# A change to a kernel

A Trainium2 kernel in raw Bass. Each change is traced through the code before it is run; then its result is given, and at the end why.

## The inputs

From the reference program:

~~~python
D_MODEL = 1024
BATCH = 1
SEQ = 512
DEPTH = 2
PLE_DIM = 256
FOX_HEADS = 8
FOX_HEAD_DIM = 64
FOX_WIDTH = FOX_HEADS * FOX_HEAD_DIM
HG_HEADS = 4
HG_KEY_DIM = 128
HG_VAL_DIM = 128
HG_WIDTH = HG_HEADS * HG_VAL_DIM
MIX_WIDTH = FOX_WIDTH + HG_WIDTH
IN_COLS = 3 * FOX_WIDTH + FOX_HEADS + 4 * HG_WIDTH
QUERY_BLOCK = 128
HG_CHUNK = 32
PEER_HEADS = 8
PEER_N_KEYS = 128
PEER_N_EXPERTS = PEER_N_KEYS * PEER_N_KEYS
PEER_QUERY_DIM = 256
PEER_HALF_DIM = PEER_QUERY_DIM // 2
PEER_TOPK = 16
PEER_TOKEN_BLOCK = 128
DEEPNORM_ALPHA = (2 * DEPTH) ** 0.25
DEEPNORM_BETA = (8 * DEPTH) ** -0.25
LN_EPS = 1e-5
RMS_EPS = 1e-6
MASK_VALUE = -1e30
LB_FLOOR = 1e-30
kernel_name = 'hybrid_fox_hgrn2_peer_deepnorm'
_drawn_inputs = setup_inputs
def setup_inputs(seed: int = 0) -> dict:
    key = jax.random.key(seed)
    ks = jax.random.split(key, 24)
    def nrm(k, shape, std):
        return std * jax.random.normal(k, shape, jnp.float32)
    beta = DEEPNORM_BETA
    col_scale = jnp.concatenate([
        jnp.ones((2 * FOX_WIDTH,), jnp.float32),
        jnp.full((FOX_WIDTH,), beta, jnp.float32),
        jnp.ones((FOX_HEADS + 2 * HG_WIDTH,), jnp.float32),
        jnp.full((HG_WIDTH,), beta, jnp.float32),
        jnp.ones((HG_WIDTH,), jnp.float32)])
    return {
        'x': nrm(ks[0], (BATCH, SEQ, D_MODEL), 1.0),
        'p': nrm(ks[1], (DEPTH, BATCH, SEQ, PLE_DIM), 1.0),
        'emb_ln_g': 1.0 + nrm(ks[2], (D_MODEL,), 0.02),
        'emb_ln_b': nrm(ks[3], (D_MODEL,), 0.02),
        'w_in': nrm(ks[4], (DEPTH, D_MODEL, IN_COLS), D_MODEL ** -0.5) * col_scale,
        'fox_fb': 1.0 + nrm(ks[5], (DEPTH, FOX_HEADS), 0.5),
        'fox_norm_g': 1.0 + nrm(ks[6], (DEPTH, FOX_WIDTH), 0.02),
        'hg_lb_logits': nrm(ks[7], (DEPTH, HG_HEADS * HG_KEY_DIM), 0.5),
        'hg_norm_g': 1.0 + nrm(ks[8], (DEPTH, HG_WIDTH), 0.02),
        'w_out': nrm(ks[9], (DEPTH, MIX_WIDTH, D_MODEL), beta * MIX_WIDTH ** -0.5),
        'ln1_g': 1.0 + nrm(ks[10], (DEPTH, D_MODEL), 0.02),
        'ln1_b': nrm(ks[11], (DEPTH, D_MODEL), 0.02),
        'peer_wq': nrm(ks[12], (DEPTH, D_MODEL, PEER_HEADS * PEER_QUERY_DIM), D_MODEL ** -0.5),
        'peer_keys': nrm(ks[13], (DEPTH, PEER_HEADS, 2, PEER_N_KEYS, PEER_HALF_DIM), PEER_HALF_DIM ** -0.5),
        'peer_u': nrm(ks[14], (DEPTH, PEER_N_EXPERTS, D_MODEL), D_MODEL ** -0.5),
        'peer_v': nrm(ks[15], (DEPTH, PEER_N_EXPERTS, D_MODEL), beta * PEER_HEADS ** -0.5),
        'ple_gate_w': nrm(ks[16], (DEPTH, D_MODEL, D_MODEL), D_MODEL ** -0.5),
        'ple_w': nrm(ks[17], (DEPTH, PLE_DIM, D_MODEL), beta * PLE_DIM ** -0.5),
        'ln2_g': 1.0 + nrm(ks[18], (DEPTH, D_MODEL), 0.02),
        'ln2_b': nrm(ks[19], (DEPTH, D_MODEL), 0.02),
    }
def setup_inputs(seed=0):
    import zlib
    import numpy as np
    out = dict(_drawn_inputs(seed))
    spreads = {}
    factors = {'fox_norm_g': 5.213, 'hg_norm_g': 7.826}
    for name, (base, spread) in spreads.items():
        noise = np.random.default_rng([zlib.crc32(name.encode()), seed]).standard_normal(out[name].shape)
        drawn = base * np.exp(spread * noise) if base else spread * noise
        out[name] = __import__('jax').numpy.asarray(drawn.astype(out[name].dtype))
    for name, factor in factors.items():
        out[name] = (out[name] * factor).astype(out[name].dtype)
    return out
~~~

## The kernel

This version passes the check below. Parts that the changes do not touch are left out, as marked.

~~~python
from contextlib import ExitStack
import concourse.bass as bass
from concourse import mybir
P = 128
T = 512
D = 1024
NT = T // P
NC = D // P
FH, FD = 8, 64
FW = FH * FD
HH, HD = 4, 128
HW = HH * HD
IN_COLS = 3 * FW + FH + 4 * HW
PH, NK, TOPK = 8, 128, 16
# ... lines 15 to 17 left out
BANKS = 8
PANEL = 512
KC = NC // 2
RING = 4
GROUP = 4
UPANELS = NK // GROUP
CHUNK = 4
TB = P // 4
DT = T - P
BLOCKS = DT // TB
PAIR = 2
# ... lines 29 to 37 left out
ADDED = [min(SLOTS, max(0, (tile_ - LATE_DOTS) * SLOTS // (NK - 1 - GROUP - LATE_DOTS))) for tile_ in range(NK)]
UBUF, VBUF = 5, 8
URING, VRING = 3, 4
ABANKS, GBANKS, IOTA_BANK = (4, 5, 0), (1, 2), 3
SIGMOID_BANKS = (0, 1, 2, 4, 5)
PLE_BANKS = (1, 2, 0, 5, 3, 6, 4, 7)
WSLOTS = 4
TILE_SLOTS = 4
LEVELS = 8
# ... lines 47 to 60 left out
class Signal:
    def __init__(self, sem, per_layer, before=0):
        self.sem, self.per_layer, self.before, self.made = sem, per_layer, before, 0
def build(nc, x, pT, emb_g, emb_b, w_in, fox_fb, fox_g, lbl, hg_g, w_out, ln1_g, ln1_b,
# ... lines 65 to 68 left out
    act_dram = nc.dram_tensor("act_scratch", (DEPTH, UPANELS, P, GROUP * DT), F32).ap()
# ... lines 70 to 81 left out
    S_OUT = 2 + 2 * KC * 7
    with ExitStack() as ctx:
# ... lines 84 to 86 left out
        def sig(name, per_layer, before=0):
            s = Signal(ctx.enter_context(nc.semaphore(name)), per_layer, before)
            names.append((name, s))
            return s
        ps = ctx.enter_context(nc.psum_tensor("ps", [P, BANKS, 512], F32))
        h = sb("h", [P, NT, D])
        with ExitStack() as shared:
            hT_hi, hT_lo = (shared.enter_context(nc.sbuf_tensor(n, [P, NC, T], F32R)) for n in ("hT_hi", "hT_lo"))
# ... lines 95 to 103 left out
        with ExitStack() as shared:
            u_hi, u_lo = (half(n, URING * D)[:].rearrange("p (b c n) -> p b c n", b=URING, c=NC)
                          for n in ("u_hi", "u_lo"))
        with ExitStack() as shared:
            half("below_w", 8192)
            w_hi, w_lo = (half(n, GROUP * DT)[:].rearrange("p (g t) -> p g t", g=GROUP) for n in ("w_hi", "w_lo"))
# ... lines 110 to 128 left out
        biases_s = sb("biases_s", [P, 1 + 2 * DEPTH, NC])
# ... lines 130 to 162 left out
        gact = part(6144, GROUP, DT)
# ... lines 164 to 174 left out
        def wact(q):
            return part((23552, 0, 3072, 20480)[q % WSLOTS] if q else 6144, GROUP, DT)
        def gin(q):
            return part((6144, 1536, 4608, 22016)[q % WSLOTS] if q else 20480, BLOCKS, GROUP, TB)
# ... lines 179 to 182 left out
        u_rows_in = [part(24576, D), lng[:, 0, :], lng[:, 1, :], ng[:].rearrange("p a d -> p (a d)"),
                     pTs[:].rearrange("p a t -> p (a t)")]
        v_rows_in = [rows_mem[:, k, :] for k in range(VBUF)]
        def zed_pieces(hd):
            if hd % 2:
                return [rows_mem[:, 0:2, :].rearrange("p a (l t) -> p (a l) t", t=T),
                        rows_mem[:, 2:4, :].rearrange("p a (l t) -> p (a l) t", t=T)[:, 0:3]]
            return [lng[:].rearrange("p a (l t) -> p (a l) t", t=T),
                    pTs[:], part(6144, 1, T)]
        def zed(hd, lev):
# ... lines 193 to 198 stand in the diff
        ple_gate = lng[:].rearrange("p a (b n) -> p (a b) n", n=512)
        cand_s = work[:, 0:PH * CAND].rearrange("p (h c) -> p h c", c=CAND)
        cand_i = work[:, 400:400 + PH * CAND].rearrange("p (h c) -> p h c", c=CAND)
        pick = work[:, 800:800 + TOPK * CAND].rearrange("p (k c) -> p k c", c=CAND)
        exp_u = work[:, 1600:1856].bitcast(U32).rearrange("p (a s) -> p a s", a=2)
        top_u = work[:, 1856:1920].bitcast(U32).rearrange("p (a k) -> p a k", k=TOPK)
        probs = work[:, 0:1024].rearrange("p (a n) -> p a n", a=2)
        probsT = work[:, 1024:2048].rearrange("p (a n) -> p a n", a=2)
        AT = rows_mem[:, 4, 0:4 * P].rearrange("p (a g n) -> p a g n", a=2, n=P)
        ffw = work[0:FH, 0:3 * T].rearrange("p (a t) -> p a t", a=3)
# ... lines 209 to 264 left out
        turned = sig("turned", 3 * NC)
        hT_hi_ready = sig("hT_hi_ready", 3 * NC)
        hT_lo_ready = sig("hT_lo_ready", 3 * NC)
# ... lines 268 to 271 left out
        products = sig("products", 3 * (len(MIXER_PANELS) + len(GATE_PANELS)))
# ... lines 273 to 282 left out
        hdec_ready = sig("hdec_ready", 1)
        qk_ready = sig("qk_ready", 12)
        v_ready = sig("v_ready", 8)
        hg_sig = sig("hg_sig", NT)
        silu_ready = sig("silu_ready", NT)
        NS = FH * NT
        scored = sig("scored", NS)
        nmax_ready = sig("nmax_ready", NS)
        probs_ready = sig("probs_ready", NS)
        probs_turned = sig("probs_turned", NS)
        probsT_ready = sig("probsT_ready", NS)
# ... lines 294 to 300 stand in the diff
        gains_read = sig("gains_read", 1)
        squares = sig("squares", 1 + NH)
        a_done = sig("a_done", NH)
        at_ready = sig("at_ready", MASKED * NH)
        o_done = sig("o_done", HH * NT)
        o_out = sig("o_out", HH * NT)
        kd_turned = sig("kd_turned", HH * (NT - 1))
        kdT_ready = sig("kdT_ready", HH * (NT - 1))
        u_done = sig("u_done", HH * (NT - 1))
        state_ready = sig("state_ready", HH * (NT - 1))
        mix_ready = sig("mix_ready", 2)
# ... lines 312 to 344 left out
        w_first = sig("w_first", GROUP)
# ... lines 346 to 350 left out
        w_lo_ready = sig("w_lo_ready", NK)
        y_done = sig("y_done", NK)
        y_tile = sig("y_tile", 2)
        y_added = sig("y_added", 7)
# ... lines 355 to 364 left out
        class Program:
# ... lines 366 to 369 left out
            def mark(self, ins, s, n=1):
                ins.then_inc(s.sem, n)
                s.made += n
                return s.made - self.layer * s.per_layer
            def link(self, ins, s):
                self.need(s, self.mark(ins, s))
        def product(pr, n):
            if n % 4 < 3:
                pr.need(products, n // 4 * 3 + n % 4 + 1)
            else:
                pr.need(ring_used, 2 + 2 * KC * (n // 4 + 1))
        def a_bank(j):
            return ps[:, ABANKS[j % 3], :]
        def g_bank(k):
            return ps[:, GBANKS[k % 2], :]
# ... lines 385 to 391 stand in the diff
        G_T3 = 16
        G_Q = G_T3 + NC
        Q_AT, S_AT = (0, 4, 12, 20), (8, 16, 24, 28)
        def bank(g):
            return ps[:, g % BANKS, :]
        def head_tile(s):
            return 2 * (s // (2 * NT)) + s % 2, s // 2 % NT
        def fox_s_bank(s):
            return ps[:, (0, 5)[s % 2], :]
        fox_t_bank, fox_o_bank = ps[:, 6, :], ps[:, 7, :]
# ... lines 402 to 405 left out
        def _(sp):
# ... lines 407 to 413 left out
            for layer in range(0, DEPTH):
                pr = Program(sp, layer)
                at = bass.ds(layer, 1)
                def load_panel(k):
                    dst = panel[:, k % 2]
                    if k == 0:
                        src = w_in[at, :, 3 * FW:3 * FW + P].rearrange("l (c p) n -> p (l c) n", p=P)
                        dst = dst[:, 0:NC * P].rearrange("p (c n) -> p c n", n=P)
# ... lines 422 to 460 left out
                for j in range(NK):
                    if j == 6 * TILE_SLOTS:
                        sp.wait_ge(dotted.sem, layer * dotted.per_layer + SLOTS)
                        for k, a in enumerate((ln2_g, ln2_b)):
                            pr.mark(sp.dma_start(lng[:, k, :], row(a)), ln2_in, 16)
                    if j < TILE_SLOTS:
                        sp.wait_ge(u_lo_ready.sem, layer * u_lo_ready.per_layer + NK - TILE_SLOTS + j + 1)
                    else:
                        need_v_lo(pr, j - TILE_SLOTS)
                    pr.mark(sp.dma_start(v_tile(j), v[layer, group(j // GROUP) * GROUP + j % GROUP]),
                            v_in[j % TILE_SLOTS], 16)
        @block.tensor
        def _(pe):
# ... lines 474 to 495 stand in the diff
                def next_chunk():
                    pe.wait_ge(ring_lo_ready.sem, layer * ring_lo_ready.per_layer + used[0] + 1)
                    at = (used[0] % RING) * PANEL
                    ring = ((ring_hi, ring_lo) if used[0] < S_OUT else
                            (ring3_hi, ring3_lo) if used[0] < S_WQ else (ring2_hi, ring2_lo))
                    return [w[:, at:at + PANEL] for w in ring]
                def matmul3(o, lhs, rhs, start, stop):
                    for n, (a, b_) in enumerate(((1, 0), (0, 1), (0, 0))):
                        mm = nc.tensor.matmul(o, lhs[a], rhs[b_], start=(start and n == 0), stop=(stop and n == 2))
                    return mm
                def project(bank_for, by_token, after_turn=None, tiles_last=False, halfway=None):
                    o4 = []
                    for c in range(NC - RING if tiles_last else NC):
                        if halfway is not None and c == KC - 1:
                            halfway()
                        if after_turn is not None:
                            turned_in(after_turn, c)
                        w = next_chunk()
                        for m in range(4):
                            if c == 0:
                                o4.append(bank_for(m))
                            if by_token:
                                mm = matmul3(o4[m], [x_[:, c, m * P:(m + 1) * P] for x_ in (hT_hi, hT_lo)], w,
                                             c == 0, c == NC - 1)
                            else:
                                mm = matmul3(o4[m], [x_[:, m * P:(m + 1) * P] for x_ in w],
                                             [x_[:, c, :] for x_ in (hT_hi, hT_lo)], c == 0, c == NC - 1)
                            if m == 3:
                                pr.mark(mm, ring_used)
                            elif c == NC - 1:
                                pr.mark(mm, products)
                        used[0] += 1
                    if tiles_last:
                        late = []
                        for m in range(4):
                            for c in range(NC - RING, NC):
                                if m == 0:
                                    late.append(next_chunk())
                                    used[0] += 1
                                mm = matmul3(o4[m], [x_[:, c, m * P:(m + 1) * P] for x_ in (hT_hi, hT_lo)],
                                             late[c - NC + RING], False, c == NC - 1)
                                if m == 3:
# ... lines 538 to 545 stand in the diff
                    w = next_chunk()
                    for c in range(4):
                        turned_in(0, 4 * part_ + c)
                        mm = matmul3(o, [x_[:, c * P:(c + 1) * P] for x_ in w],
                                     [x_[:, 4 * part_ + c, :] for x_ in (hT_hi, hT_lo)],
                                     part_ + c == 0, part_ == 1 and c == 3)
                    used[0] += 1
                    pr.mark(mm, ring_used)
                for k in range(7):
                    freed_by, n = [(hf_ready, 0), (qk_ready, 0), (silu_ready, 0), (v_ready, 0), (qk_ready, 4),
                                   (qk_ready, 8), (v_ready, 4)][k]
                    project(lambda m: take(G_PROJ + 1 + 4 * k + m, (freed_by, n + m + 1)), k in (2, 3, 6))
# ... lines 558 to 582 left out
                def fox_turn(s):
# ... lines 584 to 586 left out
                    for j in range(head_tile(s)[1] + 1):
                        mm = nc.tensor.transpose(fox_t_bank[:, j * P:(j + 1) * P], probs[:, s % 2, j * P:(j + 1) * P],
                                                 ident)
                    pr.mark(mm, probs_turned)
                def fox_values(s):
# ... lines 592 to 595 left out
                    for j in range(i + 1):
                        mm = nc.tensor.matmul(fox_o_bank[:, 0:FD], probsT[:, s % 2, j * P:(j + 1) * P],
                                              fv[:, j, hd * FD:(hd + 1) * FD], start=(j == 0), stop=(j == i))
                    pr.mark(mm, pv_done)
                def level_products(j):
# ... lines 601 to 607 left out
                    for lev in range(MASKED):
                        kk, qq = (level(lev), level(lev)) if lev else (kT[:, hd, toks], hqT[:, hd, toks])
                        mm = nc.tensor.matmul(level_bank(lev // 3)[:, lev % 3 * P:(lev % 3 + 1) * P], kk, qq,
# ... lines 611 to 617 left out
                    pr.mark(mm, a_done)
# ... lines 619 to 624 left out
                def hg_outputs(j):
# ... lines 626 to 635 left out
                    for g in range(2):
                        mm = nc.tensor.matmul(hg_o_bank[:, 0:HD], AT[:, j % 2, g, :], vv,
                                              start=(g == 0 and i == 0), stop=(g == 1))
                    pr.mark(mm, o_done)
# ... lines 640 to 671 left out
                for g in range(8):
# ... lines 673 to 675 left out
                    for c in range(2):
                        mm = nc.tensor.matmul(ps[:, PLE_BANKS[g], :], pT_rows[:, c, i * P:(i + 1) * P],
                                              ple_rows[:, c, half * 512:(half + 1) * 512], start=(c == 0), stop=(c == 1))
                    pr.mark(mm, pled)
                    if g == 5:
                        pe.wait_ge(mix_ready.sem, layer * mix_ready.per_layer + 1)
                        pe.wait_ge(ple_kept.sem, layer * ple_kept.per_layer + 5)
                        freed.clear()
                        turn(mix, G_T2[0], 1, chunks=range(KC))
                def turn_recurrence():
                    pe.wait_ge(mix_ready.sem, layer * mix_ready.per_layer + 2)
                    turn(mix, G_T2[1], 1, chunks=range(KC, NC))
                def out_bank(half, i):
# ... lines 689 to 691 left out
                    return take(G_OUT[half] + i, (pre1, 4 * half + i + 1))
# ... lines 693 to 696 left out
                def query_panel(k):
                    project(lambda m: take(G_Q + Q_AT[k] + m, ((pq_act, pq_dve)[m % 2], 2 * k + m // 2 + 1)), False,
                            None if k else 2)
                def key_scores(k):
                    pe.wait_ge(pq_act.sem, layer * pq_act.per_layer + 2 * k + 2)
                    pe.wait_ge(pq_dve.sem, layer * pq_dve.per_layer + 2 * k + 2)
                    for i in range(NT):
                        o = take(G_Q + S_AT[k] + i, (score_sb, NT * k + i + 1))
                        for a in range(4):
                            mm = nc.tensor.matmul(o[:, a * NK:(a + 1) * NK],
                                                  pqT[:, 4 * k + a, i * P:(i + 1) * P],
                                                  keys_s[:, 4 * k + a, :], start=True, stop=True)
                        pr.mark(mm, key_scored)
# ... lines 710 to 718 left out
                freed.clear()
                def take5(g, release):
                    assert g == len(freed), (g, len(freed))
                    if g >= 5:
                        pr.need(*freed[g - 5])
                    freed.append(release)
# ... lines 725 to 728 left out
                for j in range(NK):
# ... lines 730 to 734 left out
                    for c in range(NC):
                        mm = matmul3(a_bank(j)[:, 0:DT], [x_[:, j % URING, c, :] for x_ in (u_hi, u_lo)],
                                     [x_[:, c, P:T] for x_ in (hT_hi, hT_lo)], c == 0, c == NC - 1)
                    pr.mark(mm, a_full)
                    if j in TURNS:
# ... lines 740 to 745 left out
                        for k in range(3):
                            mm = nc.tensor.transpose(table_bank[:, k * P:(k + 1) * P], table[:, k, :], ident)
                        pr.mark(mm, table_turned)
                    if 0 <= j - FIRST_CHUNK < NG:
# ... lines 750 to 753 left out
                        if j - 1 in TURNS or j - 5 in TURNS:
                            pe.wait_ge(tab_ready.sem, layer * tab_ready.per_layer + sum(turn_ < j for turn_ in TURNS))
                        for c in range(CHUNK):
                            mm = nc.tensor.matmul(g_bank(k)[:, c * NK:(c + 1) * NK],
                                                  hot1[:, k % 2, c, :], hot2[:, k % 2, c, :], start=True, stop=True)
                        pr.mark(mm, g_full)
                pe.wait_ge(g_kept.sem, layer * g_kept.per_layer + NG)
                def second(j, i, half):
                    return matmul3(bank(2 * i + half), [x_[:, j % GROUP, i * P:(i + 1) * P] for x_ in (w_hi, w_lo)],
                                   [x_[:, j % VRING, half * 512:(half + 1) * 512] for x_ in (v_hi, v_lo)],
                                   j == 0, j == NK - 1)
                for j in range(NK - GROUP):
                    need_v_lo(pr, j)
                    pe.wait_ge(w_lo_ready.sem, layer * w_lo_ready.per_layer + j + 1)
                    for k in range(6):
                        i, half = k // 2, k % 2
                        if j == 0 and k in ABANKS:
                            pe.wait_ge(gelu_done.sem, layer * gelu_done.per_layer
# ... lines 772 to 787 stand in the diff
            for i in range(NT):
                act.wait_ge(var_ready.sem, i + 1)
                nc.scalar.activation(rstd[:, i:i + 1], rstd[:, i:i + 1], ACT.Sqrt).then_inc(root_ready.sem, 1)
                act.wait_ge(rstd_ready.sem, i + 1)
                nc.scalar.activation(h[:, i, :], h[:, i, :], ACT.Copy, scale=rstd[:, i:i + 1]).then_inc(h_ready.sem, 1)
            act.wait_ge(biases_in.sem, 16)
            for layer in range(0, DEPTH):
                pr = Program(act, layer)
                def turn(g0, n, chunks=range(NC)):
                    for c in chunks:
                        act.wait_ge(turned.sem, layer * turned.per_layer + n * NC + c + 1)
                        if n == 1:
                            ins = nc.scalar.copy(hT_hi[:, c, :], bank(g0 + c - chunks[0]))
                        else:
                            ins = nc.scalar.activation(hT_hi[:, c, :], bank(g0 + c), ACT.Identity,
# ... lines 803 to 821 left out
                turn(G_T1, 0)
# ... lines 823 to 829 left out
                high_parts(2 + NC + RING - 1)
# ... lines 831 to 833 left out
                high_parts(2 + 2 * NC + RING - 1)
# ... lines 835 to 837 left out
                high_parts(2 + 2 * NC + RING + 3)
# ... lines 839 to 841 left out
                high_parts(2 + 3 * NC + RING - 1)
                for i in range(NT):
                    product(pr, 8 + i)
                    pr.mark(nc.scalar.activation(silu[:, i, :], bank(G_PROJ + 9 + i), ACT.Sigmoid), hg_sig)
                high_parts(2 + 3 * NC + RING + 2)
                act.wait_ge(b_ready.sem, layer * b_ready.per_layer + 1)
                pr.mark(nc.scalar.activation(qe, b, ACT.Exp), b_exp)
                for hd in range(HH):
                    for i in range(NT):
                        last = nc.scalar.activation(kd[:, hd, i * P:(i + 1) * P], b[:, hd, i * P:(i + 1) * P], ACT.Exp,
                                                    scale=-1.0, bias=b[:, hd, (i + 1) * P - 1:(i + 1) * P])
# ... lines 853 to 864 stand in the diff
                act.wait_ge(hdec_ready.sem, layer * hdec_ready.per_layer + 1)
                for k, dst in enumerate((fqT, fkT)):
                    high_parts(2 + (5 + k) * NC + RING - 1)
                    for m in range(4):
                        product(pr, 16 + 4 * k + m)
                        pr.mark(nc.scalar.copy(dst[:, m, :], bank(G_PROJ + 17 + 4 * k + m)), qk_ready)
                high_parts(S_OUT)
                def fox_exps(s):
                    n = (head_tile(s)[1] + 1) * P
                    act.wait_ge(nmax_ready.sem, layer * nmax_ready.per_layer + s + 1)
                    if s >= 2:
# ... lines 876 to 949 left out
                turn(G_T2[1], 1, range(KC, NC))
# ... lines 951 to 988 left out
                def activations(j):
                    n, g = j // GROUP, j % GROUP
# ... lines 991 to 993 left out
                    if g % PAIR == PAIR - 1 and n < UPANELS - 1:
                        act.wait_ge(gelu_done.sem, layer * gelu_done.per_layer + j + 1)
                        g0 = g - PAIR + 1
                        pr.mark(act.dma_start(act_dram[layer, n, :, g0 * DT:(g + 1) * DT],
                                              gact[:, g0:g + 1].rearrange("p g t -> p (g t)")),
                                act_out[g // PAIR], 16)
                def keep_gates(k):
# ... lines 1001 to 1007 left out
                    if k % 8 == 7:
# ... lines 1009 to 1011 left out
                        pr.mark(nc.scalar.copy(gin(0)[:, b_], gmat[:, b_ % 2, NK - GROUP:NK, :]), last_gates)
# ... lines 1013 to 1021 left out
                def split_v(j):
# ... lines 1023 to 1026 left out
                    else:
                        act.wait_ge(y_done.sem, layer * y_done.per_layer + j - VRING + 1)
                    pr.mark(nc.scalar.copy(v_hi[:, j % VRING], v_tile(j)), v_hi_ready)
                def fetch(q):
# ... lines 1031 to 1033 left out
                    pr.mark(act.dma_start(gin(q).rearrange("p j g t -> p j (g t)"),
                                          gate_dram[layer, :, :, n * GROUP:(n + 1) * GROUP, :]
                                          .rearrange("j p g t -> p j (g t)")), gate_in[r], 16)
                def split_w(j):
                    n, g = j // GROUP, j % GROUP
                    if n == 0:
                        act.wait_ge(w_first.sem, layer * w_first.per_layer + g + 1)
                    elif g == 0:
                        act.wait_ge(w_ready.sem, layer * w_ready.per_layer + n)
                    if j >= GROUP:
                        act.wait_ge(y_done.sem, layer * y_done.per_layer + j - GROUP + 1)
# ... lines 1045 to 1048 left out
                for j in range(NK):
# ... lines 1050 to 1055 left out
                    elif j < NK - 1:
# ... lines 1057 to 1074 left out
                for j in range(NK):
# ... lines 1076 to 1086 left out
                    if j % GROUP == 2 and j > 2 and j // GROUP + WSLOTS - 1 < UPANELS:
                        act.wait_ge(w_lo_ready.sem, layer * w_lo_ready.per_layer + j // GROUP * GROUP)
                        fetch(j // GROUP + WSLOTS - 1)
# ... lines 1090 to 1095 left out
        def _(pool):
            pool.wait_ge(const_in.sem, 16)
            pool.sem_inc(ring_used.sem, ring_used.before)
            for layer in range(0, DEPTH):
                pr = Program(pool, layer)
                def split(src, n, e):
# ... lines 1102 to 1107 left out
                    else:
                        made = e + 1 if e < 2 else n - (S_OUT - 2)
                        nc.gpsimd.tensor_tensor(r_hi[:, at], src, zeros, ALU.subtract).then_inc(ring_hi_ready.sem, 1)
                        pool.wait_ge(ring_hi_ready.sem, layer * ring_hi_ready.per_layer + made)
                    nc.gpsimd.tensor_tensor(r_lo[:, at], src, r_hi[:, at].bitcast(F32),
                                            ALU.subtract).then_inc(ring_lo_ready.sem, 1)
# ... lines 1114 to 1144 left out
                for j in range(NK):
                    pool.wait_ge(u_hi_ready.sem, layer * u_hi_ready.per_layer + j + 1)
                    pr.mark(nc.gpsimd.tensor_tensor(u_lo[:, j % URING].rearrange("p c n -> p (c n)"), u_tile(j),
                                                    u_hi[:, j % URING].rearrange("p c n -> p (c n)").bitcast(F32),
                                                    ALU.subtract), u_lo_ready)
# ... lines 1150 to 1158 left out
                def v_lo_part(j):
                    if j % 2:
                        pool.wait_ge(v_hi_ready.sem, layer * v_hi_ready.per_layer + j + 1)
                        pr.mark(nc.gpsimd.tensor_tensor(v_lo[:, j % VRING], v_tile(j), v_hi[:, j % VRING].bitcast(F32),
                                                        ALU.subtract), v_lo_odd)
# ... lines 1164 to 1177 left out
        def _(dve):
# ... lines 1179 to 1183 left out
            def centred(i, src, gains):
                return nc.vector.scalar_tensor_tensor(out=h[:, i, :], in0=src, scalar=mv[:, i, 0:1], in1=gains,
                                                      op0=ALU.subtract, op1=ALU.mult)
            for i in range(NT):
# ... lines 1188 to 1192 left out
                nc.vector.tensor_scalar(rstd[:, i:i + 1], mv[:, i, 1:2], LN_EPS, None, ALU.add).then_inc(var_ready.sem, 1)
# ... lines 1194 to 1199 left out
            def set_up():
# ... lines 1201 to 1209 left out
                for k in range(DEPTH):
                    last = nc.vector.tensor_tensor(lb_in[:, k, :], lb_in[:, k, :], lb_t[:, 0, :], ALU.subtract)
# ... lines 1212 to 1222 left out
                for k in range(1, DEPTH):
                    ordered(nc.vector.tensor_tensor(lb_t[:, 0, :], lb_t[:, 0, :], lb_in[:, k, :], ALU.add))
# ... lines 1225 to 1229 left out
                for k in range(1, DEPTH):
                    ordered(nc.vector.tensor_tensor(lb_all[:, k, :], lb_all[:, k - 1, :], lb_in[:, k, :], ALU.add))
                ordered(nc.vector.tensor_copy(lb_t[:, 0, :], lb_in[:, 0, :]))
                for k in range(DEPTH):
                    last = nc.vector.tensor_tensor(lb_all[:, k, :], lb_all[:, k, :], lb_t[:, 0, :], ALU.subtract)
                ordered(last)
                assert done[0] == setup.before, done[0]
            for layer in range(0, DEPTH):
# ... lines 1238 to 1243 left out
                def turn(g0, n, chunks=range(NC)):
                    for c in chunks:
                        dve.wait_ge(hT_hi_ready.sem, layer * hT_hi_ready.per_layer + n * NC + c + 1)
                        lo, hi_ = hT_lo[:, c, :], hT_hi[:, c, :].bitcast(F32)
                        if n == 1:
                            if c == 2:
                                dve.wait_ge(pled.sem, layer * pled.per_layer + 8)
                            ins = nc.vector.tensor_tensor(lo, bank(g0 + c - chunks[0]), hi_, ALU.subtract)
                        else:
                            ins = nc.vector.scalar_tensor_tensor(out=lo, in0=bank(g0 + c),
                                                                 scalar=biases_s[:, 2 * layer + n // 2, c:c + 1],
                                                                 in1=hi_, op0=ALU.add, op1=ALU.subtract)
                        pr.mark(ins, hT_lo_ready)
                def biased(i, n):
                    dve.wait_ge(turned.sem, layer * turned.per_layer + n * NC + NC)
                    pr.mark(nc.vector.tensor_tensor(h[:, i, :], h[:, i, :], lng[:, 1, :], ALU.add), h_biased)
                turn(G_T1, 0)
                dve.wait_ge(ring_used.sem, layer * ring_used.per_layer + ring_used.before + 2)
                dve.wait_ge(ff_in.sem, layer * ff_in.per_layer + 16)
                step(nc.vector.tensor_scalar(ffw[:, 0, :], bank(G_PROJ)[0:FH, :], ff_bias[:], None, ALU.add))
# ... lines 1264 to 1270 left out
                step(nc.vector.tensor_scalar(lb[:, 1, :], lb_now, -1.0, 1.0, ALU.mult, ALU.add))
# ... lines 1272 to 1278 left out
                step(nc.vector.tensor_scalar(kT, gt[0], 1.0, None, ALU.add))
# ... lines 1280 to 1284 left out
                for m in range(HH):
                    last = nc.vector.tensor_scalar(gt[0][:, m, :], gt[0][:, m, :], lb[:, 0, m:m + 1], None, ALU.add)
# ... lines 1287 to 1292 left out
                step(nc.vector.tensor_tensor(gt[1], gt[1], gt[2], ALU.add))
                for m in range(HH):
                    last = nc.vector.tensor_tensor_scan(out=b[:, m, :], data0=reset, data1=gt[1][:, m, :],
                                                        initial=0.0, op0=ALU.mult, op1=ALU.add)
# ... lines 1297 to 1303 left out
                                           qe.rearrange("p h (i t) -> p h i t", t=P)[:, :, :, P - 1]))
                dve.wait_ge(qk_ready.sem, layer * qk_ready.per_layer + 4)
                nc.vector.tensor_tensor(qe, qe, hqT, ALU.mult)
                dve.wait_ge(d_exp.sem, layer * d_exp.per_layer + 1)
                pr.mark(nc.vector.tensor_tensor(kd, kd, kT, ALU.mult), hdec_ready)
                def exponents(hd, levels):
                    if hd >= 2:
                        dve.wait_ge(a_done.sem, layer * a_done.per_layer + NT * (hd - 1))
                    for lev in levels:
                        m = 2 ** (lev - 1)
                        bb = b[:, hd, :].rearrange("p (g a m) -> p g a m", a=2, m=m)
# ... lines 1315 to 1322 stand in the diff
                        m = 2 ** (lev - 1)
                        zz, kk, qq = (x_.rearrange("p (g a m) -> p g a m", a=2, m=m)
                                      for x_ in (zed(hd, lev), kT[:, hd, :], hqT[:, hd, :]))
                        nc.vector.tensor_tensor(zz[:, :, 0, :], zz[:, :, 0, :], kk[:, :, 0, :], ALU.mult)
                        last = nc.vector.tensor_tensor(zz[:, :, 1, :], zz[:, :, 1, :], qq[:, :, 1, :], ALU.mult)
                    if levels[-1] == LEVELS - 1:
                        pr.mark(last, z_ready)
                dve.wait_ge(hdec_ready.sem, layer * hdec_ready.per_layer + 1)
                def values(dst, n):
                    for i in range(NT):
                        product(pr, n + i)
                        pr.mark(nc.vector.tensor_copy(dst[:, i, :], bank(G_PROJ + 1 + n + i)), v_ready)
                exponents(0, LOW)
                values(hi, 12)
                exponents(0, HIGH)
                times_keys_queries(0, range(1, LEVELS))
                dve.wait_ge(ff_e.sem, layer * ff_e.per_layer + 1)
                step(nc.vector.scalar_tensor_tensor(out=ffw[:, 2, :], in0=ffw[:, 0, :], scalar=0.0, in1=ffw[:, 1, :],
                                                    op0=ALU.min, op1=ALU.subtract))
                step(nc.vector.memset(ffw[:, 1, :], 1.0))
                step(nc.vector.tensor_tensor_scan(out=ffw[:, 0, :], data0=ffw[:, 1, :], data1=ffw[:, 2, :],
                                                  initial=0.0, op0=ALU.mult, op1=ALU.add))
# ... lines 1345 to 1347 left out
                for low in negc_lo:
                    last = nc.vector.tensor_tensor(low, negc, negc_hi[0].bitcast(F32), ALU.subtract)
# ... lines 1350 to 1365 left out
                def fox_norm():
                    dve.wait_ge(squares.sem, layer * squares.per_layer + 1 + NH)
                    root(nc.vector.tensor_scalar(fox_ssq[:], fox_ssq[:], 1.0 / FW, RMS_EPS, ALU.mult, ALU.add))
# ... lines 1369 to 1387 left out
                def carry(j):
# ... lines 1389 to 1393 left out
                    else:
                        dve.wait_ge(state_ready.sem, layer * state_ready.per_layer + up)
                        ins = nc.vector.scalar_tensor_tensor(out=state[:, hd, :], in0=state[:, hd, :],
                                                             scalar=eblast[:, j:j + 1], in1=decay_bank[:, 0:HD],
                                                             op0=ALU.mult, op1=ALU.add)
                    pr.mark(ins, state_ready)
                for j in range(NH + 1):
                    if j < NH:
                        fox_max(2 * j)
                    if j >= 1:
                        fox_sum(2 * j - 1)
                    if j < NH:
# ... lines 1406 to 1413 stand in the diff
                    if j >= 1 and (j - 1) % NT < NT - 1:
                        carry(j - 1)
                fox_norm()
                dve.wait_ge(o_out.sem, layer * o_out.per_layer + HH * NT)
                dve.wait_ge(mix_ready.sem, layer * mix_ready.per_layer + 1)
                dve.wait_ge(squares.sem, layer * squares.per_layer + 1 + NH)
                o_hg = mix[:, :, FW:2 * FW]
                root(nc.vector.tensor_scalar(ssq[:], ssq[:], 1.0 / HD, RMS_EPS, ALU.mult, ALU.add))
                step(nc.vector.reciprocal(ssq[:], ssq[:]))
                for i in range(NT):
# ... lines 1424 to 1432 left out
                turn(G_T2[1], 1, range(KC, NC))
                def mixed(g):
# ... lines 1435 to 1439 left out
                    pr.mark(nc.vector.scalar_tensor_tensor(out=hh, in0=hh, scalar=ALPHA, in1=bank(G_OUT[half] + i),
                                                           op0=ALU.mult, op1=ALU.add), pre1)
# ... lines 1442 to 1449 left out
                def variance(i):
                    step(nc.vector.bn_aggr(mv[:, i, :], stat[:, i, :]))
                    pr.mark(nc.vector.tensor_scalar(rstd[:, i:i + 1], mv[:, i, 1:2], LN_EPS, None, ALU.add), var_ready)
                def tile_centred(i, roots, src=None):
                    ins = centred(i, h[:, i, :] if src is None else src, lng[:, 0, :])
                    if src is None:
                        step(ins)
                    else:
                        pr.link(ins, y_added)
                    pr.need(root_ready, roots)
                    return pr.mark(nc.vector.reciprocal(rstd[:, i:i + 1], rstd[:, i:i + 1]), rstd_ready)
                def tile_output(i, roots, src=None):
                    pr.need(rstd_ready, tile_centred(i, roots, src))
                    pr.mark(nc.vector.scalar_tensor_tensor(out=h[:, i, :], in0=h[:, i, :], scalar=rstd[:, i:i + 1],
                                                           in1=lng[:, 1, :], op0=ALU.mult, op1=ALU.add), h_ready)
# ... lines 1465 to 1480 left out
                def key_tops(i, q, part_):
# ... lines 1482 to 1487 left out
                    for a in range(4 * q, 4 * q + 4):
                        if part_ in (0, 3):
                            last = nc.vector.max(tt[:, a, at_], values[:, a, :])
                        elif part_ in (1, 4):
# ... lines 1492 to 1497 left out
                def routing(i, k):
                    ti = top_i[i % 2].rearrange("p (h a) k -> p h a k", a=2)
                    ts = top[:, i % 2].rearrange("p (h a) k -> p h a k", a=2)
                    if k == 5:
                        step(nc.vector.tensor_scalar(ti[:, :, 0, :], ti[:, :, 0, :], float(NK), None, ALU.mult))
                        off = 0
                        for a in range(8):
                            nb = STAIR[a]
                            for src, dst in ((ts, cand_s), (ti, cand_i)):
                                nc.vector.tensor_tensor(dst[:, :, off:off + nb], src[:, :, 1, 0:nb],
                                                        src[:, :, 0, a:a + 1].to_broadcast([P, PH, nb]), ALU.add)
                            off += nb
                        for src, dst in ((ts, cand_s), (ti, cand_i)):
                            last = nc.vector.tensor_tensor(dst[:, :, off:CAND], src[:, :, 0, 8:TOPK],
                                                           src[:, :, 1, 0:1].to_broadcast([P, PH, 8]), ALU.add)
# ... lines 1513 to 1528 left out
                    if k == 8:
                        pr.need(routed, pr.mark(nc.vector.tensor_copy(sel_p[:], sel_u[:]), routed))
                        pr.mark(nc.vector.tensor_tensor(gate_e[:], sel_s[:], sel_s[:, :, 0:1]
                                                        .to_broadcast([P, PH, TOPK]), ALU.subtract), sel_shift)
                    if 9 <= k < 17:
# ... lines 1534 to 1541 left out
                        step(nc.vector.tensor_reduce(expert[:, a * TOPK:(a + 1) * TOPK], pick, AX_X, ALU.add))
                    if k == 17 and i == 0:
                        pr.mark(nc.vector.tensor_scalar(idx0, expert[:], float(layer * NE), None, ALU.add), idx_ready)
# ... lines 1545 to 1552 left out
                    if k == 18:
                        dve.wait_ge(sel_exp.sem, layer * sel_exp.per_layer + i + 1)
                        step(nc.vector.tensor_reduce(gsum[:, 0, :], gate_e[:], AX_X, ALU.add))
# ... lines 1556 to 1563 left out
                def ple(g):
# ... lines 1565 to 1574 left out
                    pr.mark(nc.vector.scalar_tensor_tensor(out=hh, in0=hh, scalar=ALPHA, in1=gg,
                                                           op0=ALU.mult, op1=ALU.add), acc_init)
# ... lines 1577 to 1587 left out
                def dot(s):
# ... lines 1589 to 1591 left out
                    pr.mark(nc.vector.tensor_tensor_reduce(out=spare, in0=u_rows_in[s % UBUF], in1=x_rows, scale=1.0,
                                                           scalar=0.0, op0=ALU.mult, op1=ALU.add,
# ... lines 1594 to 1643 left out
                def weights_first(g):
                    if g == 0:
                        dve.wait_ge(last_gates.sem, layer * last_gates.per_layer + BLOCKS)
                    dve.wait_ge(gelu_done.sem, layer * gelu_done.per_layer + NK - GROUP + g + 1)
                    ww = wact(0)[:, g].rearrange("p (j t) -> p j t", t=TB)
                    pr.mark(nc.vector.tensor_tensor(ww, ww, gin(0)[:, :, g], ALU.mult), w_first)
                def low_w(j):
                    dve.wait_ge(w_hi_ready.sem, layer * w_hi_ready.per_layer + j + 1)
                    pr.mark(nc.vector.tensor_tensor(w_lo[:, j % GROUP], wact(j // GROUP)[:, j % GROUP],
                                                    w_hi[:, j % GROUP].bitcast(F32), ALU.subtract), w_lo_ready)
                def low_v(j):
                    if j % 2 == 0:
                        dve.wait_ge(v_hi_ready.sem, layer * v_hi_ready.per_layer + j + 1)
                        pr.mark(nc.vector.tensor_tensor(v_lo[:, j % VRING], v_tile(j), v_hi[:, j % VRING].bitcast(F32),
                                                        ALU.subtract), v_lo_even)
                def add_row(s):
# ... lines 1660 to 1664 left out
                    pr.mark(nc.vector.scalar_tensor_tensor(out=acc0, in0=v_rows_in[s % VBUF],
                                                           scalar=wgt0[:, s:s + 1], in1=acc0,
                                                           op0=ALU.mult, op1=ALU.add), rows_added)
# ... lines 1668 to 1675 left out
                for j in range(NK):
# ... lines 1677 to 1680 left out
                    if j % GROUP == 1 and j // GROUP + 1 < UPANELS:
                        weights(j // GROUP + 1)
# ... lines 1683 to 1701 left out
                def summed_variance(i):
                    if i < 3:
                        dve.wait_ge(y_tile.sem, layer * y_tile.per_layer + i)
                    else:
                        dve.wait_ge(y_done.sem, layer * y_done.per_layer + NK)
                    for half in range(2):
                        hh = h[:, i, half * 512:(half + 1) * 512]
                        n = pr.mark(nc.vector.tensor_tensor(hh, hh, bank(2 * (i - 1) + half), ALU.add), y_added)
                    pr.need(y_added, n)
# ... lines 1711 to 1728 left out
        for name, s in names:
            if s.made and s.made != DEPTH * s.per_layer:
                raise AssertionError(f"{name}: {s.made} in all, not {DEPTH * s.per_layer}")
def constants():
# ... lines 1733 to 1738 left out
    levels = [s == t]
    for lev in range(1, LEVELS):
        m = 2 ** (lev - 1)
        pairs = (s // (2 * m) == t // (2 * m)) & (s % (2 * m) < m) & (t % (2 * m) >= m)
        if lev < MASKED:
            levels.append(pairs)
        else:
            levels[0] = levels[0] | pairs
    starts = np.tile((np.arange(T) % P != 0), (P, 1))
    return np.ascontiguousarray(np.concatenate([ident, causal, iota] + levels + [starts], axis=1).astype(np.float32))
def kernel(**inputs):
# ... lines 1750 to 1754 left out
    arrays = {
# ... lines 1756 to 1763 left out
        "u": a["peer_u"].reshape(depth, NK, NK, NC, P).transpose(0, 2, 4, 3, 1).reshape(depth, NK, P, NC * NK),
# ... lines 1765 to 1769 left out
        .reshape(1 + 2 * depth, NC, P).transpose(2, 0, 1),
# ... lines 1771 to 1783 left out
~~~

## The check

Each version is built for the chip and then run in the instruction-level simulator with its race detector on. The run must end, and the outputs must be finite and agree with the reference within bounds. A version can fail by a data race, a semaphore race, a deadlock, NaN or inf, wrong values, a read of memory that it has not written, or a refusal by the build. The simulator fills memory that was never written with NaN and refuses most reads of bytes that still belong to an earlier tile.

## Change 1, to the kernel above

~~~diff
--- before.py
+++ after.py
@@ -193,6 +193,7 @@
             return [piece[:, k, :] for piece in zed_pieces(hd) for k in range(piece.shape[1])][lev - 1]
         LOW, HIGH = range(1, 5), range(5, LEVELS)
         EXP_LEVELS = {1: (1, 2), 2: (3, 4, 5), 3: (6, 7)}
+        MADE_LEVELS = ({0: (1, 2), 1: (3, 4, 5), 2: (6, 7)}, {0: (1, 2, 3, 4), 1: (5, 6, 7)})
         zed_junk = part(7168, 512)
         ple_rows = rows_mem[:, 5:7, :]
         pT_rows = rows_mem[:, 7, :].rearrange("p (c t) -> p c t", t=T)
@@ -294,7 +295,7 @@
         pv_done = sig("pv_done", NS)
         fox_out = sig("fox_out", NS)
         NH = HH * NT
-        lev_ready = sig("lev_ready", 2 * HH)
+        lev_ready = sig("lev_ready", (LEVELS - 1) * HH)
         lev_exp = sig("lev_exp", 2 * HH)
         z_ready = sig("z_ready", HH)
         rinv_ready = sig("rinv_ready", NS)
@@ -385,7 +386,7 @@
         table_bank = ps[:, GBANKS[1], :]
         def need_v_lo(pr, j):
             pr.need(v_lo_odd if j % 2 else v_lo_even, j // 2 + 1)
-        G_T1 = 0
+        G_T1 = 6
         G_PROJ = G_T1 + NC
         G_T2 = (0, 8)
         G_OUT = (4, 12)
@@ -474,22 +475,34 @@
             pe.wait_ge(const_in.sem, 16)
             for layer in range(0, DEPTH):
                 pr = Program(pe, layer)
-                freed = []
+                freed = [None] * G_T1
                 def take(g, release):
                     assert g == len(freed), (g, len(freed))
-                    if g >= BANKS:
+                    if g >= BANKS and freed[g - BANKS] is not None:
                         pr.need(*freed[g - BANKS])
                     freed.append(release)
                     return bank(g)
                 def turn(src, g0, n, tiles_before=None, chunks=range(NC)):
-                    o = {c: take(g0 + c - chunks[0], (hT_lo_ready, n * NC + c + 1)) for c in chunks}
-                    for i in range(NT):
+                    o = {}
+                    def turn_blocks(i, blocks):
                         if tiles_before is not None:
                             pe.wait_ge(h_ready.sem, layer * h_ready.per_layer + h_ready.before + tiles_before + i + 1)
-                        for c in chunks:
+                        for c in blocks:
+                            if c not in o:
+                                if n == 0 and layer > 0:
+                                    pe.wait_ge(y_added.sem, (layer - 1) * y_added.per_layer + (1, 3, 5, 7)[c // 2])
+                                o[c] = take(g0 + c - chunks[0], (hT_lo_ready, n * NC + c + 1))
                             mm = nc.tensor.transpose(o[c][:, i * P:(i + 1) * P], src[:, i, c * P:(c + 1) * P], ident)
                             if i == NT - 1:
                                 pr.mark(mm, turned)
+                    held = {0: 2, 1: 0, 2: 1}[n]
+                    soon, late = list(chunks[:len(chunks) - held]), list(chunks[len(chunks) - held:])
+                    for blocks in (soon, late):
+                        for i in range(2):
+                            if blocks:
+                                turn_blocks(i, blocks)
+                    for i in range(2, NT):
+                        turn_blocks(i, chunks)
                 def turned_in(n, c):
                     pe.wait_ge(hT_lo_ready.sem, layer * hT_lo_ready.per_layer + n * NC + c + 1)
                 used = [0]
@@ -538,8 +551,6 @@
                                     pr.mark(mm, ring_used)
                             if m < 3:
                                 pr.mark(mm, products)
-                if layer > 0:
-                    pe.wait_ge(y_added.sem, layer * y_added.per_layer)
                 turn(h, G_T1, 0, -NT)
                 o = take(G_PROJ, (ff_z, 1))
                 for part_ in range(2):
@@ -772,16 +783,19 @@
                                        + max(u for u in range(NK) if ABANKS[u % 3] == k) + 1)
                         mm = second(j, i, half)
                     pr.mark(mm, y_done)
-                for i in range(3):
-                    for j in range(NK - GROUP, NK):
-                        if i == 0:
-                            need_v_lo(pr, j)
-                            pe.wait_ge(w_lo_ready.sem, layer * w_lo_ready.per_layer + j + 1)
-                        for half in range(2):
-                            mm = second(j, i, half)
-                        if i == 2:
-                            pr.mark(mm, y_done)
-                    if i < 2:
+                last_group = range(NK - GROUP, NK)
+                ready = set()
+                for i, j in [(0, j) for j in last_group[:3]] + [(1, j) for j in last_group[:2]] + [(0, NK - 1)] + \
+                        [(1, j) for j in last_group[2:]] + [(2, j) for j in last_group]:
+                    if j not in ready:
+                        need_v_lo(pr, j)
+                        pe.wait_ge(w_lo_ready.sem, layer * w_lo_ready.per_layer + j + 1)
+                        ready.add(j)
+                    for half in range(2):
+                        mm = second(j, i, half)
+                    if i == 2:
+                        pr.mark(mm, y_done)
+                    elif j == NK - 1:
                         pr.mark(mm, y_tile)
         @block.scalar
         def _(act):
@@ -853,12 +867,12 @@
                 pr.mark(last, d_exp)
                 high_parts(2 + 4 * NC + RING)
                 def level_exps(hd, levels):
-                    act.wait_ge(lev_ready.sem, layer * lev_ready.per_layer + 2 * hd + (1 if levels[-1] in LOW else 2))
+                    act.wait_ge(lev_ready.sem, layer * lev_ready.per_layer + (LEVELS - 1) * hd + levels[-1])
                     for lev in levels:
                         last = nc.scalar.activation(zed(hd, lev), zed(hd, lev), ACT.Exp)
                         if lev in (LOW[-1], HIGH[-1]):
                             pr.mark(last, lev_exp)
-                act.wait_ge(lev_ready.sem, layer * lev_ready.per_layer + 2)
+                act.wait_ge(lev_ready.sem, layer * lev_ready.per_layer + LEVELS - 1)
                 for piece in zed_pieces(0):
                     last = nc.scalar.activation(piece, piece, ACT.Exp)
                 pr.mark(last, lev_exp, 2)
@@ -1315,8 +1329,7 @@
                         dd = zed(hd, lev).rearrange("p (g a m) -> p g a m", a=2, m=m)
                         mid = bb[:, :, 0, m - 1:m].to_broadcast([P, T // (2 * m), m])
                         nc.vector.tensor_tensor(dd[:, :, 0, :], mid, bb[:, :, 0, :], ALU.subtract)
-                        last = nc.vector.tensor_tensor(dd[:, :, 1, :], bb[:, :, 1, :], mid, ALU.subtract)
-                    pr.mark(last, lev_ready)
+                        pr.mark(nc.vector.tensor_tensor(dd[:, :, 1, :], bb[:, :, 1, :], mid, ALU.subtract), lev_ready)
                 def times_keys_queries(hd, levels):
                     dve.wait_ge(lev_exp.sem, layer * lev_exp.per_layer + 2 * hd + (1 if levels[-1] in LOW else 2))
                     for lev in levels:
@@ -1406,8 +1419,9 @@
                         fox_max(2 * j + 1)
                         masked(j)
                         ahead, turn_ = j // NT + 1, j % NT
-                        if ahead < HH and turn_ < 2:
-                            exponents(ahead, (LOW, HIGH)[turn_])
+                        made = MADE_LEVELS[min(ahead - 1, 1)]
+                        if ahead < HH and turn_ in made:
+                            exponents(ahead, made[turn_])
                         fox_sum(2 * j)
                         if ahead < HH and turn_ >= 2:
                             times_keys_queries(ahead, (LOW, HIGH)[turn_ - 2])
~~~

### Trace

1. The diff, hunk by hunk.
 - `MADE_LEVELS`: which recurrence levels DVE makes on which turn.
 - `lev_ready`: 2*HH = 8 becomes (LEVELS-1)*HH = 28 per layer.
 - `G_T1`: 0 becomes 6, so `G_PROJ` is 14. This rotates the PSUM banks of the first turn and the projections.
 - `take`/`turn` on PE: `freed` starts with six `None`; banks are taken lazily, with `y_added` waits inside. The transpose order changes to "soon" and "late" chunks.
 - The blanket `y_added` wait before `turn(h, G_T1, 0, -NT)` is removed.
 - Final W·V group: the (i, j) order changes; `y_tile` and `y_done` marks are rearranged.
 - ACT `level_exps` and the head 0 wait: new thresholds.
 - DVE `exponents`: one mark per level.
 - DVE main loop: uses `MADE_LEVELS`.

2. `lev_ready` count. Head 0 runs `exponents(0, LOW)` (levels 1..4, 4 marks) and `exponents(0, HIGH)` (5..7, 3 marks), 7 in all. Head 1 makes 2+3+2 = 7. Heads 2 and 3 make 4+3 = 7 each. The total is 28, equal to the declared per-layer count. Each mark sits on the second subtract of its level. The Trainium skill (TensorE page) gives the DVE queue as strict FIFO, and the first subtract of the level writes the other half of `dd` ahead of it, as it did when one mark served a whole group.

3. ACT thresholds. Head 0 waits 7, after level 7. Head 1 with `EXP_LEVELS[1]` = (1,2) waits 7+2 = 9, (3,4,5) waits 12, (6,7) waits 14. For head 3, (1,2) waits 23 and (6,7) waits 28. Levels are always made in rising order within a head, so the count identifies exactly levels 1..levels[-1].

4. Can DVE and ACT now block each other? For ahead=1, DVE makes (1,2) at j=0, (3,4,5) at j=1 and (6,7) at j=2. At j=2, after `fox_sum(4)`, it calls `times_keys_queries(1, LOW)`, which waits `lev_exp` 2*1+1 = 3. That mark is on level 4, in the (3,4,5) exponential group, needing `lev_ready` 12, made at j=1. At j=3 HIGH waits `lev_exp` 4, needing `lev_ready` 14, made at j=2 before that wait. The ACT call positions are left out, but the level groups are keyed 1, 2, 3, and each needs levels made on the preceding turn at latest. No printed wait closes a cycle. For heads 2 and 3 the DVE schedule equals the former LOW/HIGH one.

5. Storage for the delayed levels. Head 1 uses `rows_mem[:, 0:2]` for levels 1..4 and the first three 512-wide pieces of `rows_mem[:, 2:4]` for 5..7. `AT` is in `rows_mem[:, 4]`, so it is disjoint. Reuse for head 2 waits `a_done` 4 and for head 3 `a_done` 8; those waits remain. `times_keys_queries(1, LOW)` touches levels 1..4 only.

6. Index discipline in `take`. For n=0, held is 2: soon = 0..5, late = 6,7. The first pass takes g = 6..11, tile 1 reuses those, and late takes g = 12,13. `len(freed)` starts at 6, so each assertion holds. g = 8..13 look at `freed[0..5]`, all `None`, so nothing is unpacked. G_PROJ = 14 looks at `freed[6]` = (`hT_lo_ready`, 1), the release of the chunk 0 bank. Each later distance is still 8. The ff bank g=14 is reused at g=22, which needs (`ff_z`, 1), the same point in k=1, m=3 as before the shift.

7. Readers follow the rotation. ACT reads `bank(g0 + c)` with `turn(G_T1, 0)`; DVE does the same. The ff result is at `bank(G_PROJ)[0:FH]`, bank 6; products are read at `bank(G_PROJ + 1 + n + i)`, `G_PROJ + 9 + i` and `G_PROJ + 17 + ...`. All printed readers are symbolic.

8. `turned` order: marks occur only at i = 3, inside `turn_blocks(3, chunks)`, in chunk order 0..7. ACT's wait for c+1 stays exact. Each block (i, c) is done once: i = 0,1 in soon and late, i = 2,3 in full. For n=1, held is 0: soon is all four chunks and late is empty, which `if blocks` skips. For n=2, held is 1, with g = 16..22 then 23; g = 23 needs `freed[15]`, reached after h tiles 0 and 1 for the other chunks. No printed producer of that `pre1` release waits on the third turn.

9. Layer 1's first turn against layer 0's sums. Banks: c=0,1 → 6,7; c=2,3 → 0,1; c=4,5 → 2,3; c=6,7 → 4,5. y tiles i=1,2,3 are read by `summed_variance` from banks 0,1; 2,3; 4,5. With the tile 0 `pr.link` giving mark 1, the sums give 2,3; 4,5; 6,7. The waits 1, 3, 5, 7 fit bank by bank. The final calls' order is among omitted lines; the seven marks and the `y_tile` order agree with this. The base `(layer-1) * 7` plus 7 equals the removed threshold. The last `second` uses banks 0..5 only and precedes the turn on PE.

10. h tile 0 read early: `turn_blocks` still waits `h_ready` per tile before every transpose group. A lower repeat (late, i=0 after i=1) is already met and is harmless.

11. Final W·V group. Order: (0,124..126), (1,124),(1,125), (0,127), (1,126),(1,127), then (2,124..127). All 12 pairs appear. First encounters of 124..127 wait for `v_lo` and `w_lo`. `y_tile` is marked at (0,127) and (1,127): 2. `y_done` is marked four times at i=2. Splits of j=127 need `y_done` 124, reached before this group, so no circular wait. When DVE starts on banks 0,1 after `y_tile` 1, PE writes banks 2..5. Start is only at j=0, so the interleaving does not disturb accumulation.

12. Does the rotation collide with fixed banks after the projections? Formerly k=5 ended in banks 5,6,7,0 and k=6 in 1..4. Now k=5 has g 35..38, banks 3,4,5,6, and k=6 has g 39..42, banks 7,0,1,2. `fox_s_bank(0)` is bank 0, now released by `v_ready` 6 rather than `qk_ready` 12; `fox_o_bank`, bank 7, by `v_ready` 5. If the first scoring waits only on `qk_ready`, it could overwrite an uncopied value product, a bank race. The waits in `fox_scores` and the place of the last `values` call are left out, so the printed lines neither establish nor exclude it.

13. Weighing. Counts, taking order, y bank reuse and level scheduling all close. No printed line proves a fault. The riskiest new access is layer 1's transpose into banks 0..5 while DVE still sums, closed by `(1, 3, 5, 7)[c // 2]`; the remaining exposure is a bank race at the start of the fox scores from step 12. The forecast is a pass, with a data race as the main alternative.

Verdict before the run: it passes the check (chance of passing: 62 in 100).

### Result

The version failed with a data race.

~~~text
PsumBankConflict: PSUM bank conflict (core 0): DVE READ(ps) and the earlier PE WRITE(ps) both use PSUM bank 0, partitions 0-31, and nothing orders them: the earlier instruction is PE instruction #733 and engine DVE is only synchronized with PE instructions through #722.
Prior Instruction I-2075 :  PE Matmult out=[dt.float32@ps_set:[[4096, 128], [1, 128]]] in=[dt.bfloat16@cb_set+128:[[256, 128], [1, 128]], dt.bfloat16@cb_set:[[256, 128], [1, 128]]] start_tensor_calc=False stop_tensor_calc=True tile_size=(128, 128) tile_position=(0, 0)  update:S[scored]++1
Current Instruction I-29694 : DVE TensorCopy wait:S[products]>=20 out=[dt.float32@arena_set+4608:[[25600, 128], [1, 512]]] in=[dt.float32@ps_set:[[4096, 128], [1, 512]]]  update:S[v_ready]++1
~~~

## Trying a fix

Step 12 names this fault. PE's `scored` matmul #733 writes `fox_s_bank(0)`; DVE's copy waits `products` 20, so n = 25 and g = 40 is bank 0, released by `v_ready` 6. PE needs a wait for the value copies before the fox scores.

~~~diff
--- before.py
+++ after.py
@@ -567,4 +567,5 @@
                                    (qk_ready, 8), (v_ready, 4)][k]
                     project(lambda m: take(G_PROJ + 1 + 4 * k + m, (freed_by, n + m + 1)), k in (2, 3, 6))
+                pe.wait_ge(v_ready.sem, layer * v_ready.per_layer + 8)
                 def fox_scores(j):
                     i = j % NT
~~~

All eight value copies of the layer now finish before PE leaves the projections, which frees banks 7, 0, 1 and 2 for the fox and recurrence work. No count changes. The new risk is a deadlock if DVE needs later PE work before its second `values` call; that call likely precedes the main loop, whose printed lines omit it. A second hidden fault in the early turn or a level schedule remains possible. Chance of passing: 82 in 100.

The patched version passed the check.

The pass confirms that `v_ready` 8 orders the copies of the last value panel before the fox scores, and shows no deadlock; the patched version was not run on a chip. The patch cures the fault and keeps every hunk. For the reported bank, `v_ready` 6 would do. The count 8 also covers the copies from banks 1 and 2; whether the work that follows needs that rests on left-out lines. The placing of the second `values` call was a guess at left-out lines.

## Why change 1 failed

The fox scores take literal banks and bypass `take`, so the release it records is not consulted. Before the change their banks belonged to the panel that fills `fkT`, an operand of the scores. A wait for all of that panel's copies would have protected the banks; the waits in `fox_scores` are left out, so this part is inferred. On a chip PE can overwrite uncopied values; the Trainium skill's PSUM page says that a TensorE write and a VectorE read at once in one bank and quadrant raise `PSUM_COLLISION` and corrupt data.

The trace in hindsight. Step 12 computed the right banks and named the right release. It then closed with "neither establish nor exclude it", and step 13 turned that into a pass. Step 13 also called layer 1's early transpose the riskiest new access, though its waits are printed and fit bank by bank, while no printed wait protects the literal fox banks.

Printed code weighed the other way. The old rotation put exactly banks 5, 6, 7, 0 under `qk_ready`, banks that the fox code uses by literal number, and kept the last value panel in 1 to 4. A shift of 6 breaks that match, and the diff adds no wait to the fox code. Step 7 called every printed reader symbolic but did not set the literal banks beside them.

The bank 7 pair in step 12 was not reported by the run; whether it was exposed rests on left-out lines, and the wait in the patched version covers it in any case. The early layer 1 turn of step 9, the level counts and the `y_tile` order all stand in the patched version, which passed with them.

To carry over. When a change shifts a rotating PSUM bank base, list the banks of the last rotating users beside every literal bank used next, and require that the next write to each shared bank be ordered after its drain, by a wait of its own or through waits that already imply it.
